# A change to a kernel

A Trainium2 kernel in raw Bass. Each change is traced through the code before it is run; then its result is given, and at the end why.

## The inputs

From the reference program:

~~~python
D_MODEL = 1024
BATCH = 1
SEQ = 256
DEPTH = 2
DEC_BATCH = 1
DEC_SEQ = 32
PAST_LEN = 256
CHUNK = 64
D_RNN = D_MODEL
RNN_BLOCKS = 16
RNN_BW = D_RNN // RNN_BLOCKS
CONV_W = 4
RG_C = 8.0
HEAD_DIM = 64
N_Q_HEADS = D_MODEL // HEAD_DIM
N_KV_HEADS = 2
GQA = N_Q_HEADS // N_KV_HEADS
WINDOW = 128
WIN_CHUNKS = WINDOW // CHUNK
ROPE_THETA = 10000.0
N_EXPERTS = 64
TOP_K = 8
N_GROUPS = 8
TOPK_GROUPS = 4
D_EXPERT = 256
D_SHARED = 256
ROUTED_SCALE = 2.5
MOE_BLOCK = 128
DN_ALPHA = (2 * DEPTH) ** 0.25
DN_BETA = (8 * DEPTH) ** -0.25
LN_EPS = 1e-5
Q_OFF = D_RNN
K_OFF = Q_OFF + N_Q_HEADS * HEAD_DIM
V_OFF = K_OFF + N_KV_HEADS * HEAD_DIM
GR_OFF = V_OFF + N_KV_HEADS * HEAD_DIM
GA_OFF = GR_OFF + D_MODEL
IN_COLS = GA_OFF + D_MODEL
kernel_name = 'hawk_swa_moe_streaming_step'
~~~

The reference program's inputs, by name, type and shape:

~~~text
x_prompt: float32 [1, 256, 1024]
x_sample: float32 [1, 32, 1024]
cache_k: float32 [2, 1, 128, 2, 64]
cache_v: float32 [2, 1, 128, 2, 64]
state_h: float32 [2, 1, 1024]
state_conv: float32 [2, 1, 3, 1024]
w_in: float32 [2, 1024, 4352]
conv_w: float32 [2, 4, 1024]
conv_b: float32 [2, 1024]
w_a: float32 [2, 16, 64, 64]
b_a: float32 [2, 1024]
w_x: float32 [2, 16, 64, 64]
b_x: float32 [2, 1024]
a_param: float32 [2, 1024]
sinks: float32 [2, 16]
w_br_rnn: float32 [2, 1024, 1024]
w_br_attn: float32 [2, 1024, 1024]
w_out: float32 [2, 1024, 1024]
ln1_g: float32 [2, 1024]
ln1_b: float32 [2, 1024]
w_router: float32 [2, 1024, 64]
e_bias: float32 [2, 64]
w1: float32 [2, 64, 1024, 256]
w3: float32 [2, 64, 1024, 256]
w2: float32 [2, 64, 256, 1024]
ws1: float32 [2, 1024, 256]
ws3: float32 [2, 1024, 256]
ws2: float32 [2, 256, 1024]
ln2_g: float32 [2, 1024]
ln2_b: float32 [2, 1024]
~~~

## The kernel

This version passes the check below. Parts that the changes do not touch are left out, as marked.

~~~python
from contextlib import ExitStack
import concourse.bass as bass
from concourse import mybir
F32 = mybir.dt.float32
F32R = mybir.dt.float32r
I32 = mybir.dt.int32
ALU = mybir.AluOpType
ACT = mybir.ActivationFunctionType
AX_X = mybir.AxisListType.X
P = 128
D = 1024
KC = D // P
TP, TS = 256, 32
T = TP + TS
TOK = [(0, 128), (128, 128), (256, 32)]
NT = len(TOK)
# ... lines 17 to 21 left out
NE, TOPK, NG, TOPG = 64, 8, 8, 4
EPG = NE // NG
DE = 256
ME = DE // P
ROUTED_SCALE = 2.5
SCALE = HD ** -0.5
WIN = 128
# ... lines 29 to 31 left out
Q_OFF, K_OFF = D, 2 * D
V_OFF = K_OFF + NKV * HD
GR_OFF = V_OFF + NKV * HD
# ... lines 35 to 40 stand in the diff
XC = (CONV_W - 1) + TP + (CONV_W - 1) + TS
US = TP + (CONV_W - 1)
U = US + TS
V_CW, V_CB, V_BA, V_BX, V_AP, V_G1, V_B1, V_G2, V_B2, V_H0, V_CS = 0, 4, 5, 6, 7, 8, 9, 10, 11, 12, 13
NV = 16
CONSTS = dict(ident=P, upper=P, ones=P, mask=3 * P, cos=T, sin=T, iota=QUAD * CAP, pads=4, thr=MAX_ROUNDS - 1, valid=NT, blank=NT)
C_AT, _n = {}, 0
for _k, _w in CONSTS.items():
    C_AT[_k] = _n
    _n += _w
# ... lines 51 to 65 stand in the diff
SLOT_INC = [sum(16 * DMAS.get(PIECES[d][0], 1) for d in range(s, ND, RING)) for s in range(RING)]
VECTOR_DMAS, CACHED_DMAS = 11, 6
EXPERTS_AFTER = (D_G, D_G + 2, D_G + 4, D_ROUTER + 2, D_ROUTER + 2, D_ROUTER + 2)
GATES_AHEAD = ((0, 1), (2, 3), (4,))
GATES_WITH = ((5, 6), (7,), (8,), (9, 10), (11,), (12, 13), (14,), (15,))
H_WITH = 2
# ... lines 72 to 77 stand in the diff
    with ExitStack() as ctx:
        def sb(name, shape, dt=F32, scope=ctx):
            return scope.enter_context(nc.sbuf_tensor(name, shape, dt))
        def sem(name):
            return ctx.enter_context(nc.semaphore(name))
# ... lines 83 to 85 left out
        ps = ctx.enter_context(nc.psum_tensor("ps", [P, 8, 512], F32))
        cst = sb("cst", [P, NCONST])
        C = {k: cst[:, C_AT[k]:C_AT[k] + w] for k, w in CONSTS.items()}
        ident = C["ident"]
# ... lines 90 to 93 left out
        xT = sb("xT", [P, KC, T])
        prm_all = sb("prm_all", [P, depth, NV * KC])
        gperm_all = sb("gperm_all", [P, depth, 2, KC])
        ebias_all = sb("ebias_all", [P, depth, NE])
        sink_all = sb("sink_all", [P, depth, NQ])
        kcT_all = sb("kcT_all", [P, depth, WIN])
        vc_all = sb("vc_all", [P, depth, NKV * HD])
        sinkP = sb("sinkP", [P, depth, KC, 2, 2])
        sinkS = sb("sinkS", [P, depth, 2, 2])
        c8 = sb("c8", [P, 2, depth, KC])
        stats_of = sb("stats_of", [P, NT, 2, 6])
        mv = sb("mv", [P, NT, 2])
        gate = sb("gate", [P, NT, NE])
        rank = sb("rank", [P, NT, NE])
        rounds = sb("rounds", [P, 2], I32)
        small = sb("small", [P, 4, depth, KC])
# ... lines 110 to 115 left out
        qT = sb("qT", [P, KC, T], scope=s1)
# ... lines 117 to 119 left out
        S = sb("S", [P, 2, 2, 3 * P], scope=s1)
        PTa = sb("PTa", [P, 2, 2, 3 * P], scope=s1)
        kT = sb("kT", [P, T], scope=s1)
# ... lines 123 to 143 left out
        tok = sb("tok", [P, NT, D], scope=s2a)
# ... lines 145 to 152 left out
        rt = sb("rt", [P, NT, NE], scope=s2b)
        rt2 = sb("rt2", [P, NT, NE], scope=s2b)
# ... lines 155 to 160 left out
        sel = sb("sel", [P, NT, NE], scope=s2b)
        score = sb("score", [P, NT, NE], scope=s2b)
# ... lines 163 to 166 left out
        yh = sb("yh", [P, 2, D], F32R, scope=s2)
        yl = sb("yl", [P, 2, D], F32R, scope=s2)
# ... lines 169 to 174 stand in the diff
        whi = parts[:, 0:2 * _w].rearrange("p (b x) -> p b x", b=2)
        o_hi, m_hi, h_hi = (parts[:, 2 * _w + j * _t:2 * _w + (j + 1) * _t].rearrange("p (c t) -> p c t", c=KC) for j in range(3))
# ... lines 177 to 182 left out
        rows_ready = sem("rows_ready")
        rows_kept = sem("rows_kept")
# ... lines 185 to 196 left out
        z_ready = [sem(f"z_ready{b}") for b in range(2)]
        z_free = [sem(f"z_free{b}") for b in range(2)]
# ... lines 199 to 207 left out
        q_ready = sem("q_ready")
# ... lines 209 to 236 left out
        tok_act = sem("tok_act")
        tok_dve = sem("tok_dve")
        y_rows = sem("y_rows")
        var_ready = sem("var_ready")
        dev_ready = sem("dev_ready")
# ... lines 242 to 247 stand in the diff
        sel_ready = sem("sel_ready")
# ... lines 249 to 271 left out
        wait_carried = {e.engine: sem(f"wait_carried{i}") for i, e in enumerate((nc.sync, nc.gpsimd, nc.tensor, nc.scalar, nc.vector))}
# ... lines 273 to 284 stand in the diff
                eng.wait_ge(br_rnn_ready if kind == "br_rnn" else br_ready, L * KC + 2 * ((d - D_BR) // 2) + 2)
                return
# ... lines 287 to 293 stand in the diff
                return
            eng.wait_ge(z_ready[i % 2], z_count(L, i) + 1)
        def carry_wait(eng):
            eng.sem_inc(wait_carried[eng.engine], 1)
        @block.sync
        def _(sp):
            sp.dma_start(cst[:, 0:P], inp["consts"][:, 0:P]).then_inc(ident_in, 16)
            xp = inp["x_prompt"].rearrange("b (t p) d -> p (b t) d", p=P)
            sp.dma_start(tok[:, 0:2, :], xp).then_inc(x_in, 16)
            sp.dma_start(tok[0:TS, 2, :], inp["x_sample"].rearrange("b t d -> (b t) d")).then_inc(x_in, 16)
            sp.dma_start(cst[:, P:NCONST], inp["consts"][:, P:NCONST]).then_inc(consts_in, 16)
            def load_piece(L, d):
                kind, at = PIECES[d]
# ... lines 307 to 312 left out
                elif L > 0:
                    sp.wait_ge(z_ready[1], Z_FIRST + L * Z_HALF - (Z_N - Z_SH2 - KC) // 2)
                if kind == "q":
                    for c in range(2):
                        for g in range(2):
                            x = Q_OFF + (g * KC + 2 * at + c) * HD
                            sp.dma_start(full[:, :, c * P + g * HD:c * P + g * HD + HD], rows(inp["w_in"])[:, :, x:x + HD])\
                                .then_inc(s, 16)
                elif kind == "br_attn":
                    w = inp["w_br_attn"][bass.ds(L, 1)].rearrange("l (g k p) c -> g p (l k) c", g=2, p=HD)
                    for g in range(2):
                        sp.dma_start(full[g * HD:g * HD + HD, :, :], w[g, :, :, at:at + 256]).then_inc(s, 16)
                elif kind == "router":
                    dst = slot[:, 0:KC * NE].rearrange("p (k c) -> p k c", k=KC)
                    sp.dma_start(dst, rows(inp["w_router"])).then_inc(s, 16)
                elif kind == "s2":
                    dst = slot.rearrange("p (m c) -> p m c", m=ME)
                    sp.dma_start(dst, rows(inp["ws2"])).then_inc(s, 16)
                else:
                    w = {"in": "w_in", "br_rnn": "w_br_rnn", "out": "w_out", "s1": "ws1", "s3": "ws3"}[kind]
                    sp.dma_start(full, rows(inp[w])[:, :, at:at + 256]).then_inc(s, 16)
            def load_w13(L, i, es):
                for e in es:
                    at = L * NE + i * QUAD + e
# ... lines 337 to 339 left out
            def load_w2(L, i, u):
                for e in (2 * u, 2 * u + 1):
                    at = L * NE + i * QUAD + e
                    src = inp["w2"].rearrange("l e (m p) c -> (l e) p m c", p=P)[bass.ds(at, 1)]
                    dst = experts[:, e, 2, :].rearrange("p (m c) -> p m c", m=ME)
                    sp.dma_start(dst, src.rearrange("o p m c -> p (o m) c")).then_inc(w2_in[e], 16)
# ... lines 346 to 370 left out
        def _(pool):
            pool.dma_start(raw[:, 1, :, :], inp["cache_k"].rearrange("l b t g d -> (b t) l (g d)")).then_inc(cached_in, 16)
# ... lines 373 to 378 left out
            for L in range(depth):
                for b in range(2):
                    pool.wait_ge(z_free[b], Z_FIRST + L * Z_HALF)
# ... lines 382 to 385 left out
                for j, w in enumerate(("w_x", "w_a")):
# ... lines 387 to 389 left out
                pool.wait_ge(z_free[Z_V % 2], z_count(L, Z_V) + 1)
# ... lines 391 to 410 left out
            pool.dma_start(yp, tok[:, 0:2, :]).then_inc(y_stored, 16)
            pool.dma_start(out["y_sample"].rearrange("b t d -> (b t) d"), tok[0:TS, 2, :]).then_inc(y_stored, 16)
            pool.wait_ge(y_stored, 32)
        @block.tensor
# ... lines 415 to 422 stand in the diff
                    last = mm(bank[:, 0:n], w[:, k, col:col + P], rhs(k), start=k == 0, stop=k == KC - 1)
                return last
            def over_parts(L, bank, d, col, hi, lo, ready=None):
# ... lines 426 to 428 left out
                for k in range(KC):
# ... lines 430 to 433 left out
                    mm(bank[:, 0:T], w_hi[:, k, col:col + P], hi[:, k, :], start=k == 0, stop=False)
                    mm(bank[:, 0:T], w_hi[:, k, col:col + P], lo[:, k, :], start=False, stop=False)
                    last = mm(bank[:, 0:T], w_lo[:, k, col:col + P], hi[:, k, :], start=False, stop=k == KC - 1)
                return last
            def piece(L, d):
# ... lines 439 to 447 stand in the diff
                    for h in range(2):
# ... lines 449 to 461 stand in the diff
            last.then_inc(rows_ready, 1)
            pe.wait_ge(consts_in, 16)
            done = pe.alloc_register("quads_done")
            rounds_reg = pe.alloc_register("rounds")
            pe.reg_mov(done, 0)
            for L in range(depth):
                xk = lambda k: xT[:, k, :]
                for b in range(2):
                    pe.wait_ge(z_free[b], Z_FIRST + L * Z_HALF)
                for m in range(KC):
# ... lines 472 to 481 stand in the diff
                w = dense[:, D_KV % RING, :].rearrange("p (k c) -> p k c", k=KC)
                for t, (at, n) in enumerate(TOK):
# ... lines 484 to 489 stand in the diff
                    for j in range(2):
                        bank = bank_of(L, Z_LRU + 2 * c + j)
                        mm(bank[:, 0:U], wax[:, j, c, :], u_[:, c, :], start=True, stop=True).then_inc(z_ready[j], 1)
                def gate_chunks(ms):
                    for m in ms:
                        if m % 2 == 0:
                            piece(L, D_G + m // 2)
                        over_features(bank_of(L, Z_GATE + m), D_G + m // 2, m % 2 * P, xk, T).then_inc(z_ready[m % 2], 1)
                def pair_scores(c):
# ... lines 499 to 502 left out
                    for h in range(2):
                        lo, hi = h * HD, h * HD + HD
                        mm(ps[:, 2 + h, 0:TP], qT[lo:hi, c, P:TP], kT[lo:hi, 0:TP], start=True, stop=True)
                        last = mm(ps[:, 2 + h, TP:TP + P], qT[lo:hi, c, 0:P], kT[lo:hi, 0:P], start=True, stop=True)
                    last.then_inc(s_scores, 1)
                pe.wait_ge(q_ready, L * (KC + 1) + KC + 1)
                transpose(ps[:, 7, 0:P], kT[:, TP - WIN:TP], ident)
                transpose(ps[0:TS, 7, P:2 * P], kT[:, TP:T], ident).then_inc(out_rows, 1)
                for h in range(2):
                    lo, hi = h * HD, h * HD + HD
                    for a in range(2):
                        for i in range(4):
                            q = qT[lo:hi, 4 * a + i, TP:T]
                            o = ps[32 * i:32 * i + 32, 2 + h, a * 160:a * 160 + 160]
                            mm(o[:, 0:WIN], q, kcT_all[lo:hi, L, :], start=True, stop=True)
                            last = mm(o[:, WIN:WIN + TS], q, kT[lo:hi, TP:T], start=True, stop=True)
# ... lines 519 to 521 left out
                for h in range(2):
                    for a in range(2):
                        p = S[:, 0, h, a * 160:a * 160 + 160]
                        transpose(ps[:, 4 + h, a * P:a * P + P], p[:, 0:WIN], ident)
# ... lines 526 to 529 left out
                pe.wait_ge(z_free[Z_V % 2], z_count(L, Z_V) + 1)
# ... lines 531 to 541 left out
                def pair_output(c):
# ... lines 543 to 545 left out
                    for h in range(2):
# ... lines 547 to 550 left out
                        last = mm(ps[lo:hi, 6, 0:P], v[:, 0, lo:hi], pt[:, 2 * P:3 * P], start=True, stop=True)
                    last.then_inc(s_o, 1)
                for c in range(KC):
# ... lines 554 to 564 left out
                    for h in range(2):
                        for k in range(3):
                            last = transpose(ps[:, 4 + h, k * P:k * P + P], S[:, c % 2, h, k * P:k * P + P], ident)
# ... lines 568 to 572 left out
                transpose(ps[0:8 * KC, 7, 0:P], st[:, :, :].rearrange("p v c -> p (v c)"), ident).then_inc(out_rows, 1)
                pe.wait_ge(h_ready, L + 1)
                for j in range(KC // 2):
                    for i, (hi, lo, sig) in enumerate(((h_hi, h_lo, br_rnn_ready), (o_hi, o_lo, br_ready))):
                        if j == 0 and i == 1:
                            pe.wait_ge(o_lo_ready, L + 1)
                        for m in (2 * j, 2 * j + 1):
                            if m >= 2 and i == 0:
                                pe.wait_ge(br_used, L * KC + m - 1)
                            over_parts(L, ps[:, 2 + 2 * i + m % 2, :], D_BR + 2 * j + i, m % 2 * P, hi, lo).then_inc(sig, 1)
                for m in range(KC):
                    ready = (lambda k: pe.wait_ge(m_lo_ready, L * KC + k + 1)) if m == 0 else None
                    over_parts(L, bank_of(L, Z_OUT + m), D_OUT + m // 2, m % 2 * P, m_hi, m_lo, ready).then_inc(z_ready[m % 2], 1)
                for b in range(2):
# ... lines 587 to 602 stand in the diff
                    for m in range(ME):
                        last = over_features(ps[:, 4 + 2 * j + m, :], D_ROUTER + 1 + j, m * P, xk, T)
# ... lines 605 to 607 left out
                for t in range(NT):
                    o = ps[:, 3, t * NE:t * NE + NE]
                    for x in range(t):
                        mm(o, C["ones"], sel[:, x, :], start=x == 0, stop=False)
                    mm(o, C["upper"], sel[:, t, :], start=t == 0, stop=True)
                for t in range(NT):
                    last = mm(ps[:, 3, NT * NE:(NT + 1) * NE], C["ones"], sel[:, t, :], start=t == 0, stop=t == NT - 1)
                last.then_inc(ranks, 1)
                shared_up(1)
                def shared_down():
                    d = D_ROUTER + 3
                    piece(L, d)
                    pe.wait_ge(sh_hid, (L + 1) * 2)
                    w = dense[:, d % RING, :].rearrange("p (m c) -> p m c", m=ME)
                    for c in range(KC):
                        bank = bank_of(L, Z_SH2 + c)
                        for m in range(ME):
                            last = mm(bank[:, 0:T], w[:, m, c * P:c * P + P], hs[:, m, :], start=m == 0, stop=m == ME - 1)
                        last.then_inc(z_ready[c % 2], 1)
                    for b in range(2):
                        pe.wait_ge(z_free[b], z_count(L, Z_SH2 + KC))
# ... lines 629 to 677 left out
                def combine(n, cs=range(KC)):
                    pe.wait_ge(ohT_ready, FREE + n * 2 + 2)
                    pe.wait_ge(yl_ready, FREE + n * 4 + 4)
                    for c in cs:
# ... lines 682 to 684 left out
                        for u in range(2):
                            mm(o, yh[:, u, c * P:c * P + P], ohT[:, u, :], start=u == 0, stop=False)
                            last = mm(o, yl[:, u, c * P:c * P + P], ohT[:, u, :], start=False, stop=u == 1)
                        last.then_inc(c_full, 1)
                def quad(n, first=False, last=False):
                    if not first:
# ... lines 691 to 693 left out
                    if not first:
# ... lines 695 to 705 left out
                def round_of(q, meanwhile=None):
# ... lines 707 to 710 left out
                    quad(q, first=True)
                    with pe.Fori(1, NQUAD - 1) as i:
                        quad(q + i)
                    quad(q + (NQUAD - 1), last=True)
# ... lines 715 to 720 stand in the diff
                pe.reg_mov(rounds_reg, nr)
                with pe.If_ne(rounds_reg, 1), pe.Fori(1, nr):
# ... lines 723 to 728 stand in the diff
            for b in range(2):
                pe.wait_ge(z_free[b], Z_FIRST + depth * Z_HALF)
            to_tokens(xT)
        @block.scalar
        def _(act):
            activation = nc.scalar.activation
            act.sem_inc(hidT_ready, FREE)
            def rows_of(w, at, n):
                act.dma_start(raw[at * KC:(at + n) * KC, 0, :, :], w).then_inc(vectors_in, 16)
            rows_of(inp["conv_w"].rearrange("l j (c p) -> (j c) l p", p=P), V_CW, CONV_W)
            for at, name in ((V_CB, "conv_b"), (V_BA, "b_a"), (V_BX, "b_x"), (V_AP, "a_param"), (V_G1, "ln1_g"),
                             (V_B1, "ln1_b"), (V_G2, "ln2_g"), (V_B2, "ln2_b")):
                rows_of(inp[name].rearrange("l (c p) -> c l p", p=P), at, 1)
            rows_of(inp["state_h"].rearrange("l b (c p) -> (b c) l p", p=P), V_H0, 1)
# ... lines 743 to 752 stand in the diff
                if f >= 2:
                    wait_piece_used(act, L, SPLIT[f - 2])
                for h in range(2):
                    x = slice(h * KC * P, (h + 1) * KC * P)
                    activation(whi[:, f % 2, x], dense[:, d % RING, x], ACT.Copy).then_inc(whi_ready, 1)
            def norm_rows(L, k):
                def root(t):
                    n = TOK[t][1]
# ... lines 761 to 763 left out
                for t, (at, n) in enumerate(TOK):
# ... lines 765 to 767 left out
                    for h in range(2) if t < NT - 1 else (1,):
                        last = activation(tok[0:n, t, 512 * h:512 * h + 512], ps[0:n, 2 + 2 * t + h, :], ACT.Identity,
                                          bias=mv[0:n, t, 0:1], scale=mv[0:n, t, 1:2])
# ... lines 771 to 777 stand in the diff
            rounds_reg = act.alloc_register("rounds")
# ... lines 779 to 781 left out
            act.wait_ge(rows_kept, 2)
            for L in range(depth):
                for m in range(KC):
                    bank = z_item(L, Z_RNN + m)
                    activation(B1[:, m, CONV_W - 1:CONV_W - 1 + TP], bank[:, 0:TP], ACT.Copy)
                    activation(B1[:, m, XC - TS:XC], bank[:, TP:T], ACT.Copy).then_inc(z_free[m % 2], 1)
                bank = z_item(L, Z_V)
                activation(v[:, 0:2, :], bank[:, 0:2 * P].rearrange("p (t c) -> p t c", t=2), ACT.Copy)
                activation(v[0:TS, 2, :], bank[0:TS, 2 * P:3 * P], ACT.Copy).then_inc(z_free[Z_V % 2], 1)
                for c in range(KC):
                    for j, (dst, b) in enumerate(((gx_, V_BX), (gl_, V_BA))):
                        bank = z_item(L, Z_LRU + 2 * c + j)
                        activation(dst[:, c, :], bank[:, 0:U], ACT.Sigmoid, bias=prm_all[:, L, b * KC + c:b * KC + c + 1])\
                            .then_inc(z_free[j], 1)
                def keep_gates(ms):
                    for m in ms:
                        bank = z_item(L, Z_GATE + m)
                        dst = gr_s[:, m, :] if m < KC else ga_s[:, m - KC, :]
                        activation(dst, bank[:, 0:T], ACT.Tanh, scale=0.5).then_inc(z_free[m % 2], 1)
# ... lines 801 to 808 left out
                act.wait_ge(z_free[1], z_count(L, Z_LRU + 2 * KC))
# ... lines 810 to 828 left out
                def exponentials(c):
                    w = c % 2
                    act.wait_ge(s_max, L * (KC + 1) + c + 2)
                    for b, (lo, hi) in enumerate(((0, TP), (TP, TP + P))):
# ... lines 833 to 838 left out
                for c in range(KC):
                    n = L * (KC + 1) + c + 1
                    w = c % 2
                    if c == H_WITH:
                        act.wait_ge(h_scan, L + 1)
                        activation(h_hi[:, :, 0:TP], gl_[:, :, 0:TP], ACT.Copy)
                        activation(h_hi[:, :, TP:T], gl_[:, :, US:U], ACT.Copy).then_inc(h_hi_ready, 1)
# ... lines 846 to 853 left out
                    activation(PTa[:, w, 0, :], ps[:, 4, 0:3 * P], ACT.Copy)
                    activation(PTa[:, w, 1, :], ps[:, 5, 0:3 * P], ACT.Copy).then_inc(s_pT_kept, 1)
# ... lines 856 to 858 left out
                activation(o_hi[:, :, :], qT[:, :, :], ACT.Copy).then_inc(o_hi_ready, 1)
                for j in range(KC // 2):
                    high_parts(L, 2 * j + 2)
                    for m in (2 * j, 2 * j + 1):
                        act.wait_ge(br_used, L * KC + m + 1)
                        activation(m_hi[:, m, :], mT[:, m, :], ACT.Copy).then_inc(m_hi_ready, 1)
                    high_parts(L, 2 * j + 3)
                high_parts(L, 10)
# ... lines 867 to 882 stand in the diff
                    activation(hs[:, m, :], ps[:, 4 + m, 0:T], ACT.Silu).then_inc(sh_silu, 1)
# ... lines 884 to 896 left out
                def keep_hidden(n, u):
# ... lines 898 to 900 left out
                    activation(hidT[:, :, :].rearrange("p m s -> p (m s)"), ps[:, 2, 0:ME * P], ACT.Copy).then_inc(hidT_ready, 1)
# ... lines 902 to 935 left out
                norm_back(L, V_G2, V_B2, Z_FILL2)
            for t, (at, n) in enumerate(TOK):
                act.wait_ge(tok_ps, (2 * depth + 0) * 2 * NT + 2 * t + 2)
                activation(tok[0:n, t, 512:D], ps[0:n, 3 + 2 * t, :], ACT.Copy).then_inc(y_rows, 1)
        @block.vector
        def _(dve):
            V = nc.vector
            steps = [0]
            def link(ins, plain=False):
# ... lines 945 to 947 left out
                if plain:
# ... lines 949 to 960 stand in the diff
            dve.wait_ge(rows_kept, 2)
            dve.wait_ge(consts_in, 16)
            ap = prm_all[:, :, V_AP * KC:V_AP * KC + KC]
            e, s_, s2_, p_ = (small[:, j, :, :] for j in range(4))
            link(V.tensor_scalar(e, ap, -1.0, None, ALU.mult))
            V.tensor_tensor(e, e, ap, ALU.min).then_inc(neg_abs, 1)
            def decay_rates():
                dve.wait_ge(exp_abs, 1)
                link(V.tensor_scalar(s2_, e, 2.0, None, ALU.add))
                link(V.reciprocal(s2_, s2_))
                link(V.tensor_tensor(s_, e, s2_, ALU.mult))
                link(V.tensor_tensor(s2_, s_, s_, ALU.mult))
                link(V.tensor_scalar(p_, s2_, 1.0 / 17, 1.0 / 15, ALU.mult, ALU.add))
                for k in (13, 11, 9, 7, 5, 3, 1):
                    link(V.tensor_tensor(p_, p_, s2_, ALU.mult))
                    link(V.tensor_scalar(p_, p_, 1.0 / k, None, ALU.add))
                link(V.scalar_tensor_tensor(p_, p_, 2.0, s_, ALU.mult, ALU.mult))
                link(V.tensor_scalar(s_, ap, -1.0, 0.0, ALU.mult, ALU.max))
                link(V.tensor_tensor(p_, p_, s_, ALU.add))
                V.tensor_scalar(c8[:, 0, :, :], p_, -RG_C, None, ALU.mult)
                V.tensor_scalar(c8[:, 1, :, :], p_, RG_C, None, ALU.mult).then_inc(decay_set, 1)
            def sink_tables():
                dve.wait_ge(cached_in, CACHED_DMAS * 16)
                for l in range(depth):
                    sk = sink_all[:, l, :].rearrange("p (h c) -> p c h", h=2)
                    V.tensor_copy(sinkP[:, l, :, 0, :], sk)
                    last = V.tensor_copy(sinkP[:, l, :, 1, :], sk)
                link(last)
                for l in range(depth):
                    for i in range(4):
                        x = slice(32 * i, 32 * i + 32)
                        last = V.tensor_copy(sinkS[x, l, :, :], sinkP[x, l, i:KC:4, 0, :].rearrange("p a h -> p h a"))
                link(last)
# ... lines 994 to 999 left out
            def stats(L, k, eps):
# ... lines 1001 to 1018 left out
                for t, (at, n) in enumerate(TOK):
                    moments(t, n)
                    if t > 0:
                        deviation(t - 1, TOK[t - 1][1])
                t, n = NT - 1, TOK[-1][1]
                deviation(t, n)
                dve.wait_ge(norm_set, (2 * L + k + 1) * NT)
                V.tensor_scalar(tok[0:n, t, 0:512], ps[0:n, 2 + 2 * t, :], mv[0:n, t, 1:2], mv[0:n, t, 0:1],
# ... lines 1027 to 1033 stand in the diff
            rounds_reg = dve.alloc_register("rounds")
            dve.reg_mov(done, 0)
            for L in range(depth):
                for b in range(2):
                    dve.wait_ge(z_free[b], Z_FIRST + L * Z_HALF)
                prm = prm_all[:, L, :]
# ... lines 1040 to 1042 left out
                for c in range(KC):
                    dve.wait_ge(z_free[c % 2], z_count(L, Z_RNN + c) + 1)
# ... lines 1045 to 1049 left out
                        if j < CONV_W - 1:
                            link(last)
# ... lines 1052 to 1064 stand in the diff
                        a, b = 32 * x, 32 * (x ^ 1)
                        last = V.tensor_tensor(rot[a:a + 32, :], bank[b:b + 32, 0:T], C["sin"][b:b + 32, :], ALU.mult)
# ... lines 1067 to 1073 stand in the diff
                def soften(w, sinks, n):
# ... lines 1075 to 1078 left out
                def normalise(w, parts, n):
# ... lines 1080 to 1083 left out
                    for x, s in enumerate(parts):
# ... lines 1085 to 1093 left out
                for b in range(2):
                    dve.wait_ge(z_free[b], z_count(L, Z_LRU + 2 * KC))
# ... lines 1096 to 1126 left out
                def keep_output(c):
                    dve.wait_ge(s_o, L * (KC + 1) + c + 2)
                    V.tensor_copy(qT[:, c, 0:TP], ps[:, 6, 0:TP]).then_inc(o_ready, 1)
                dve.wait_ge(s_o, L * (KC + 1) + 1)
                V.tensor_copy(qT[:, :, TP:T], ps[:, 6, 0:KC * TS].rearrange("p (c t) -> p c t", c=KC)).then_inc(o_ready, 1)
# ... lines 1132 to 1150 left out
                V.tensor_tensor(o_lo[:, :, :], qT[:, :, :], as_f(o_hi[:, :, :]), ALU.subtract).then_inc(o_lo_ready, 1)
                dve.wait_ge(out_rows, 2 * L + 2)
                V.tensor_copy(st_rows[0:8 * KC, :], ps[0:8 * KC, 7, 0:P]).then_inc(out_kept, 1)
                dve.wait_ge(z_free[0], z_count(L, Z_OUT))
                dve.wait_ge(z_free[1], z_count(L, Z_OUT))
# ... lines 1156 to 1171 left out
                for m in range(KC):
                    bank = z_item(L, Z_OUT + m)
                    V.scalar_tensor_tensor(yP[:, m, :], xT[:, m, :], 2.0 * alpha, bank[:, 0:T], ALU.mult, ALU.add)\
                        .then_inc(z_free[m % 2], 1)
                    if m == 1 or m == 3:
                        low_parts(L, 10 + m // 2)
                stats(L, 0, 4.0 * LN_EPS)
                dve.wait_ge(kv_stored, (L + 1) * 64)
# ... lines 1180 to 1192 stand in the diff
                dve.wait_ge(score_ready, L + 1)
                link(V.tensor_tensor(rt[:, :, :], score[:, :, :], b3(ebias_all[:, L, :], NE), ALU.add), plain=True)
# ... lines 1195 to 1220 left out
                V.tensor_tensor(sel[:, :, :], rt2[:, :, :], valid.to_broadcast((P, NT, NE)), ALU.mult).then_inc(sel_ready, 1)
                dve.wait_ge(sel_ready, L + 1)
                link(V.tensor_tensor(gate[:, :, :], score[:, :, :], sel[:, :, :], ALU.mult))
                link(V.tensor_reduce(rs[:, 0:NT], gate[:, :, :], AX_X, ALU.add))
                link(V.tensor_tensor(rs[:, 0:NT], rs[:, 0:NT], C["blank"], ALU.add))
# ... lines 1226 to 1231 stand in the diff
                link(V.tensor_scalar(rank[:, :, :], rank[:, :, :], -1.0, None, ALU.add))
                link(V.tensor_copy(rank[TS:2 * TS, NT - 1, :], rank[0:TS, NT - 1, :]))
# ... lines 1234 to 1262 left out
                def add_output(n):
                    dve.wait_ge(c_added, FREE + n * KC)
                    for c in range(KC):
                        dve.wait_ge(c_full, FREE + n * KC + (c + 1))
                        V.tensor_tensor(ffT[:, c, :], ps[:, SWAP[c % len(SWAP)], 0:T], ffT[:, c, :], ALU.add).then_inc(c_added, 1)
# ... lines 1268 to 1281 left out
                def meanwhile():
# ... lines 1283 to 1292 left out
                    for c in range(KC):
                        bank = z_item(L, Z_SH2 + c)
                        V.scalar_tensor_tensor(ffT[:, c, :], xT[:, c, :], alpha, bank[:, 0:T], ALU.mult, ALU.add)\
                            .then_inc(z_free[c % 2], 1)
                    for b in range(2):
                        dve.wait_ge(z_free[b], z_count(L, Z_SH2 + KC))
# ... lines 1299 to 1321 left out
            for t, (at, n) in enumerate(TOK):
                dve.wait_ge(tok_ps, 2 * depth * 2 * NT + 2 * t + 1)
                V.tensor_copy(tok[0:n, t, 0:512], ps[0:n, 2 + 2 * t, :]).then_inc(y_rows, 1)
# ... lines 1325 to 1350 left out
def kernel(**inputs):
# ... lines 1352 to 1356 left out
    depth = arrays["w_in"].shape[0]
# ... lines 1358 to 1367 left out
~~~

## The check

Each version is built for the chip and then run in the instruction-level simulator with its race detector on. The run must end, and the outputs must be finite and agree with the reference within bounds. A version can fail by a data race, a semaphore race, a deadlock, NaN or inf, wrong values, a read of memory that it has not written, or a refusal by the build. The simulator fills memory that was never written with NaN and refuses most reads of bytes that still belong to an earlier tile.

## Change 1, to the kernel above

~~~diff
--- before.py
+++ after.py
@@ -35,6 +35,7 @@
 GA_OFF = GR_OFF + D
 CAP = 64
 SWAP = (0, 1, 5, 6)
+FILL = (0, 1, 4, 5, 6, 7, 2, 3)
 QUAD = 4
 NQUAD = NE // QUAD
 MAX_ROUNDS = -(-T // CAP)
@@ -51,15 +52,16 @@
 NCONST = _n
 BIG = 1.0e30
 MARK = -3.0e38
-Z_RNN, Z_Q, Z_K, Z_V, Z_LRU, Z_GATE, Z_OUT, Z_FILL1, Z_SH2, Z_FILL2, Z_N = 0, 8, 16, 17, 18, 34, 50, 58, 66, 74, 82
+Z_RNN, Z_K, Z_V, Z_Q, Z_LRU, Z_GATE, Z_OUT, Z_FILL1, Z_SH2, Z_FILL2, Z_N = 0, 8, 9, 10, 18, 34, 50, 58, 66, 74, 82
+Z_DEEP = 6
 Z_HALF = Z_N // 2
 Z_FIRST = KC // 2
-PIECES = ([("in", 256 * j) for j in range(4)] + [("q", j) for j in range(4)] + [("in", K_OFF)]
+PIECES = ([("in", 256 * j) for j in range(4)] + [("in", K_OFF)] + [("q", j) for j in range(4)]
           + [("in", GR_OFF + 256 * j) for j in range(8)]
           + [(n, 256 * j) for j in range(4) for n in ("br_rnn", "br_attn")]
           + [("out", 256 * j) for j in range(4)] + [("router", 0), ("s1", 0), ("s3", 0), ("s2", 0)])
 ND = len(PIECES)
-D_IN, D_Q, D_KV, D_G, D_BR, D_OUT, D_ROUTER = 0, 4, 8, 9, 17, 25, 29
+D_IN, D_KV, D_Q, D_G, D_BR, D_OUT, D_ROUTER = 0, 4, 5, 9, 17, 25, 29
 RING = 3
 SPLIT = list(range(D_BR, D_ROUTER))
 DMAS = {"q": 4, "br_attn": 2}
@@ -72,6 +74,8 @@
 FREE = 1
 def piece_landed(L, d):
     return L * SLOT_INC[d % RING] + sum(16 * DMAS.get(PIECES[x][0], 1) for x in range(d % RING, d + 1, RING))
+def z_bank(i):
+    return i % Z_DEEP if i < Z_LRU else i % 2
 def z_count(L, i):
     return Z_FIRST + L * Z_HALF + i // 2
 def build(nc, inp, out, depth, alpha):
@@ -169,6 +173,7 @@
         gsl = sb("gsl", [P, 2], scope=s2)
         ffT = sb("ffT", [P, KC, T], scope=s2)
         s2.close()
+        lgT = ffT[:, 0, :]
         raw = B1f[:, 0:2 * depth * P].rearrange("p (k l c) -> p k l c", k=2, l=depth)
         parts = parts_r[:, 6 * KC * DE:12 * KC * DE]
         _w, _t = KC * 256, KC * T
@@ -242,6 +247,8 @@
         norm_set = sem("norm_set")
         xh_ready = sem("xh_ready")
         xl_ready = sem("xl_ready")
+        logits_T = sem("logits_T")
+        logits_kept = sem("logits_kept")
         logits = sem("logits")
         score_clear = sem("score_clear")
         score_ready = sem("score_ready")
@@ -273,12 +280,12 @@
         block = ctx.enter_context(nc.Block())
         def wait_piece_used(eng, L, d):
             kind, at = PIECES[d]
-            if d < D_Q:
+            if d < D_KV:
                 i = Z_RNN + 2 * d + 1
-            elif d < D_KV:
-                i = Z_Q + 2 * (d - D_Q) + 1
             elif d == D_KV:
                 i = Z_V
+            elif d < D_G:
+                i = Z_Q + 2 * (d - D_Q) + 1
             elif d < D_BR:
                 i = Z_GATE + 2 * (d - D_G) + 1
             elif d < D_OUT:
@@ -287,7 +294,7 @@
             elif d < D_ROUTER:
                 i = Z_OUT + 2 * (d - D_OUT) + 1
             elif kind == "router":
-                eng.wait_ge(logits, L + 1)
+                eng.wait_ge(logits_T, L + 1)
                 return
             else:
                 eng.wait_ge(sh_ready, L * 2 + (1 if kind == "s1" else 2))
@@ -415,8 +422,11 @@
         def _(pe):
             mm, transpose = nc.tensor.matmul, nc.tensor.transpose
             def bank_of(L, i):
-                pe.wait_ge(z_free[i % 2], z_count(L, i))
-                return ps[:, i % 2, :]
+                if Z_DEEP <= i < Z_LRU:
+                    pe.wait_ge(z_free[i % 2], z_count(L, i - Z_DEEP) + 1)
+                elif i >= Z_LRU:
+                    pe.wait_ge(z_free[i % 2], z_count(L, i))
+                return ps[:, z_bank(i), :]
             def over_features(bank, d, col, rhs, n):
                 w = dense[:, d % RING, :].rearrange("p (k c) -> p k c", k=KC)
                 for k in range(KC):
@@ -439,9 +449,10 @@
                 pe.wait_ge(dense_in[d % RING], piece_landed(L, d))
             def fill_xT(wait):
                 for c in range(KC):
-                    wait(c)
+                    if c < 2:
+                        wait(c)
                     for t, (at, n) in enumerate(TOK):
-                        last = transpose(ps[:, c % 2, at:at + n], tok[0:n, t, c * P:c * P + P], ident[0:n, 0:n])
+                        last = transpose(ps[:, FILL[c], at:at + n], tok[0:n, t, c * P:c * P + P], ident[0:n, 0:n])
                     last.then_inc(z_ready[c % 2], 1)
             def to_tokens(src):
                 for t, (at, n) in enumerate(TOK):
@@ -449,13 +460,18 @@
                         for c in range(4):
                             last = transpose(ps[0:n, 2 + 2 * t + h, c * P:c * P + P], src[:, 4 * h + c, at:at + n], ident)
                         last.then_inc(tok_ps, 1)
+            def keep_clock(bank, n):
+                for _ in range(n):
+                    mm(ps[:, bank, :], ident, cst[:, 0:512], start=True, stop=True)
             for s in (w13_done, w2_done, c_full, ohT_full, hid_turned, xg_full):
                 pe.sem_inc(s, FREE)
             pe.wait_ge(ident_in, 16)
             pe.wait_ge(x_in, 32)
-            fill_xT(lambda c: pe.wait_ge(z_free[c % 2], c // 2) if c >= 2 else None)
+            fill_xT(lambda c: None)
             pe.wait_ge(vectors_in, VECTOR_DMAS * 16)
             pe.wait_ge(cached_in, CACHED_DMAS * 16)
+            for b in range(2):
+                pe.wait_ge(z_free[b], Z_FIRST)
             for l in range(depth):
                 transpose(ps[:, 2, l * P:l * P + P], raw[:, 0, l, :], ident)
                 last = transpose(ps[:, 3, l * P:l * P + P], raw[:, 1, l, :], ident)
@@ -472,10 +488,6 @@
                     if m % 2 == 0:
                         piece(L, D_IN + m // 2)
                     over_features(bank_of(L, Z_RNN + m), D_IN + m // 2, m % 2 * P, xk, T).then_inc(z_ready[m % 2], 1)
-                for c in range(KC):
-                    if c % 2 == 0:
-                        piece(L, D_Q + c // 2)
-                    over_features(bank_of(L, Z_Q + c), D_Q + c // 2, c % 2 * P, xk, T).then_inc(z_ready[c % 2], 1)
                 piece(L, D_KV)
                 over_features(bank_of(L, Z_K), D_KV, 0, xk, T).then_inc(z_ready[Z_K % 2], 1)
                 bank = bank_of(L, Z_V)
@@ -484,6 +496,10 @@
                     for k in range(KC):
                         last = mm(bank[0:n, t * P:t * P + P], xT[:, k, at:at + n], w[:, k, P:2 * P], start=k == 0, stop=k == KC - 1)
                 last.then_inc(z_ready[Z_V % 2], 1)
+                for c in range(KC):
+                    if c % 2 == 0:
+                        piece(L, D_Q + c // 2)
+                    over_features(bank_of(L, Z_Q + c), D_Q + c // 2, c % 2 * P, xk, T).then_inc(z_ready[c % 2], 1)
                 pe.wait_ge(wax_in, (L + 1) * 64)
                 for c in range(KC):
                     pe.wait_ge(u_ready, L * KC + c + 1)
@@ -587,16 +603,19 @@
                     pe.wait_ge(z_free[b], z_count(L, Z_OUT + KC))
                 pe.wait_ge(out_kept, 2 * L + 2)
                 to_tokens(yP)
+                keep_clock(0, 6)
                 pe.wait_ge(tok_act, (2 * L + 1) * NT)
                 pe.wait_ge(tok_dve, 2 * L + 1)
                 fill_xT(lambda c: bank_of(L, Z_FILL1 + c))
                 piece(L, D_ROUTER)
-                for b in range(2):
-                    pe.wait_ge(z_free[b], z_count(L, Z_FILL1 + KC))
                 w = dense[:, D_ROUTER % RING, 0:KC * NE].rearrange("p (k c) -> p k c", k=KC)
+                for k in range(KC):
+                    pe.wait_ge(z_free[k % 2], z_count(L, Z_FILL1 + k) + 1)
+                    last = mm(ps[0:NE, 0, 0:T], w[:, k, :], xT[:, k, :], start=k == 0, stop=k == KC - 1)
+                last.then_inc(logits_T, 1)
+                pe.wait_ge(logits_kept, L + 1)
                 for t, (at, n) in enumerate(TOK):
-                    for k in range(KC):
-                        last = mm(ps[0:n, 2, t * NE:t * NE + NE], xT[:, k, at:at + n], w[:, k, :], start=k == 0, stop=k == KC - 1)
+                    last = transpose(ps[0:n, 2, t * NE:t * NE + NE], lgT[0:NE, at:at + n], ident[0:NE, 0:NE])
                 last.then_inc(logits, 1)
                 def shared_up(j):
                     piece(L, D_ROUTER + 1 + j)
@@ -715,6 +734,7 @@
                     combine(q + (NQUAD - 1))
                     pe.reg_add(done, done, NQUAD)
                 round_of(pe.snap(done), meanwhile=shared_down)
+                keep_clock(2, 3)
                 pe.wait_ge(rounds_set, L + 1)
                 carry_wait(pe)
                 nr = pe.value_load(rounds[0:1, 0:1], min_val=1, max_val=MAX_ROUNDS)
@@ -723,6 +743,7 @@
                     round_of(pe.snap(done))
                 pe.wait_ge(c_added, FREE + pe.snap(done) * KC)
                 to_tokens(ffT)
+                keep_clock(0, 4)
                 pe.wait_ge(tok_act, (2 * L + 2) * NT)
                 pe.wait_ge(tok_dve, 2 * L + 2)
                 fill_xT(lambda c: bank_of(L, Z_FILL2 + c))
@@ -743,10 +764,10 @@
             rows_of(inp["state_conv"].rearrange("l b j (c p) -> (b j c) l p", p=P), V_CS, CONV_W - 1)
             def z_item(L, i):
                 act.wait_ge(z_ready[i % 2], z_count(L, i) + 1)
-                return ps[:, i % 2, :]
+                return ps[:, z_bank(i), :]
             for c in range(0, KC, 2):
                 act.wait_ge(z_ready[0], c // 2 + 1)
-                activation(xT[:, c, :], ps[:, 0, 0:T], ACT.Copy).then_inc(z_free[0], 1)
+                activation(xT[:, c, :], ps[:, FILL[c], 0:T], ACT.Copy).then_inc(z_free[0], 1)
             def high_parts(L, f):
                 d = SPLIT[f]
                 act.wait_ge(dense_in[d % RING], piece_landed(L, d))
@@ -771,7 +792,8 @@
                     last.then_inc(tok_act, 1)
             def norm_back(L, g, b, first):
                 for c in range(0, KC, 2):
-                    bank = z_item(L, first + c)
+                    act.wait_ge(z_ready[0], z_count(L, first + c) + 1)
+                    bank = ps[:, FILL[c], :]
                     activation(xT[:, c, :], bank[:, 0:T], ACT.Identity, bias=prm_all[:, L, b * KC + c:b * KC + c + 1],
                                scale=prm_all[:, L, g * KC + c:g * KC + c + 1]).then_inc(z_free[0], 1)
             done = act.alloc_register("quads_done")
@@ -867,16 +889,19 @@
                 high_parts(L, 11)
                 norm_rows(L, 0)
                 norm_back(L, V_G1, V_B1, Z_FILL1)
-                for t, (at, n) in enumerate(TOK):
-                    act.wait_ge(tok_act, (2 * L) * NT + (t + 1))
-                    if t == NT - 1:
-                        act.wait_ge(tok_dve, 2 * L + 1)
+                def keep_high(t):
+                    n = TOK[t][1]
                     activation(xh[0:n, t, :].rearrange("p (k f) -> p f k", k=KC),
                                tok[0:n, t, :].rearrange("p (f k) -> p f k", k=KC), ACT.Copy).then_inc(xh_ready, 1)
+                act.wait_ge(tok_act, (2 * L + 1) * NT)
+                act.wait_ge(tok_dve, 2 * L + 1)
+                keep_high(0)
+                keep_high(1)
                 act.wait_ge(logits, L + 1)
                 act.wait_ge(score_clear, L + 1)
                 activation(score[:, 0:2, :], ps[:, 2, 0:2 * NE].rearrange("p (t e) -> p t e", t=2), ACT.Sigmoid)
                 activation(score[0:TS, 2, :], ps[0:TS, 2, 2 * NE:3 * NE], ACT.Sigmoid).then_inc(score_ready, 1)
+                keep_high(2)
                 act.wait_ge(kv_stored, (L + 1) * 64)
                 act.wait_ge(sh_ready, L * 2 + 1)
                 for m in range(ME):
@@ -949,12 +974,12 @@
                     carry_wait(dve)
             def z_item(L, i):
                 dve.wait_ge(z_ready[i % 2], z_count(L, i) + 1)
-                return ps[:, i % 2, :]
+                return ps[:, z_bank(i), :]
             for s in (hid_ready, yl_ready, ohT_ready, c_added):
                 dve.sem_inc(s, FREE)
             for c in range(1, KC, 2):
                 dve.wait_ge(z_ready[1], c // 2 + 1)
-                V.tensor_copy(xT[:, c, :], ps[:, 1, 0:T]).then_inc(z_free[1], 1)
+                V.tensor_copy(xT[:, c, :], ps[:, FILL[c], 0:T]).then_inc(z_free[1], 1)
             dve.wait_ge(rows_ready, 1)
             V.tensor_copy(prm_all[:, :, :], ps[:, 2, 0:depth * P].rearrange("p (l c) -> p l c", l=depth)).then_inc(rows_kept, 1)
             V.tensor_copy(kcT_all[:, :, :], ps[:, 3, 0:depth * P].rearrange("p (l c) -> p l c", l=depth)).then_inc(rows_kept, 1)
@@ -1027,7 +1052,8 @@
                                 ALU.mult, ALU.add).then_inc(tok_dve, 1)
             def norm_back(L, g, b, first):
                 for c in range(1, KC, 2):
-                    bank = z_item(L, first + c)
+                    dve.wait_ge(z_ready[1], z_count(L, first + c) + 1)
+                    bank = ps[:, FILL[c], :]
                     V.tensor_scalar(xT[:, c, :], bank[:, 0:T], prm_all[:, L, g * KC + c:g * KC + c + 1],
                                     prm_all[:, L, b * KC + c:b * KC + c + 1], ALU.mult, ALU.add).then_inc(z_free[1], 1)
             done = dve.alloc_register("quads_done")
@@ -1052,13 +1078,12 @@
                     last.then_inc(u_ready, 1)
                 V.tensor_copy(st[:, 2:5, :], B1[:, :, TP:TP + 3].rearrange("p c j -> p j c"))
                 V.tensor_copy(st[:, 5:8, :], B1[:, :, XC - 3:XC].rearrange("p c j -> p j c")).then_inc(xc_used, 1)
-                if L == 0:
-                    decay_rates()
-                    sink_tables()
                 rot = tmp[:, :, :].rearrange("p a t -> p (a t)")[:, 0:T]
-                for c in range(KC + 1):
-                    i = Z_Q + c
-                    dst = qT[:, c, :] if c < KC else kT[:, :]
+                for c in range(-1, KC):
+                    i = Z_Q + c if c >= 0 else Z_K
+                    dst = qT[:, c, :] if c >= 0 else kT[:, :]
+                    if c == 0:
+                        dve.wait_ge(z_free[Z_V % 2], z_count(L, Z_V) + 1)
                     bank = z_item(L, i)
                     V.tensor_tensor(dst, bank[:, 0:T], C["cos"], ALU.mult)
                     for x in range(4):
@@ -1067,7 +1092,10 @@
                     last.then_inc(z_free[i % 2], 1)
                     dve.wait_ge(z_free[i % 2], z_count(L, i) + 1)
                     V.tensor_tensor(dst, dst, rot, ALU.add).then_inc(q_ready, 1)
-                    dve.wait_ge(q_ready, L * (KC + 1) + c + 1)
+                    dve.wait_ge(q_ready, L * (KC + 1) + c + 2)
+                if L == 0:
+                    decay_rates()
+                    sink_tables()
                 dve.wait_ge(out_rows, 2 * L + 1)
                 V.tensor_copy(k_rows[:, 0, :], ps[:, 7, 0:P])
                 V.tensor_copy(k_rows[0:TS, 1, :], ps[0:TS, 7, P:2 * P]).then_inc(out_kept, 1)
@@ -1180,13 +1208,18 @@
                 V.memset(score[:, 2, :], 0.0).then_inc(score_clear, 1)
                 V.memset(xh[2 * TS:P, NT - 1, :].bitcast(F32), 0.0)
                 norm_back(L, V_G1, V_B1, Z_FILL1)
-                for t, (at, n) in enumerate(TOK):
+                def keep_low(t):
+                    n = TOK[t][1]
                     dve.wait_ge(xh_ready, L * NT + t + 1)
                     low = xl[:, t, :] if t < NT - 1 else xh[TS:2 * TS, t, :]
                     V.tensor_tensor(low.rearrange("p (k f) -> p f k", k=KC),
                                     tok[0:n, t, :].rearrange("p (f k) -> p f k", k=KC),
                                     xh[0:n, t, :].bitcast(F32).rearrange("p (k f) -> p f k", k=KC), ALU.subtract)\
                         .then_inc(xl_ready, 1)
+                keep_low(0)
+                dve.wait_ge(logits_T, L + 1)
+                V.tensor_copy(lgT[0:NE, :], ps[0:NE, 0, 0:T]).then_inc(logits_kept, 1)
+                keep_low(1)
                 b3 = lambda x, k: x.rearrange("p (o k) -> p o k", o=1).to_broadcast((P, NT, k))
                 V.tensor_copy(gsp[:, :, 8:12], b3(C["pads"], 4))
                 V.tensor_copy(tr[:, :, 4:8], b3(C["pads"], 4))
@@ -1226,6 +1259,7 @@
                 link(V.reciprocal(rs[:, 0:NT], rs[:, 0:NT]))
                 rb = rs[:, 0:NT].rearrange("p (t o) -> p t o", o=1).to_broadcast((P, NT, NE))
                 V.scalar_tensor_tensor(gate[:, :, :], gate[:, :, :], ROUTED_SCALE, rb, ALU.mult, ALU.mult).then_inc(gate_ready, 1)
+                keep_low(2)
                 dve.wait_ge(ranks, L + 1)
                 link(V.scalar_tensor_tensor(rank[:, :, :], ps[:, 3, 0:NT * NE].rearrange("p (t e) -> p t e", t=NT), 1.0,
                                             sel[:, :, :], ALU.add, ALU.mult))
~~~

### Trace

1. The hunks in order.
- Constants: `FILL` names eight PSUM banks for the xT fill.
- Item map: `Z_K, Z_V` move ahead of `Z_Q`; `Z_DEEP = 6`; `PIECES` and `D_KV, D_Q` follow.
- `z_bank`: items 0..17 use banks `i % 6`, later ones `i % 2`.
- `lgT = ffT[:, 0, :]`; semaphores `logits_T`, `logits_kept`.
- `wait_piece_used`: K/V before q; router by `logits_T`.
- PE `bank_of`: no wait for items 0..5, a wait on item i-6 for 6..17, the old wait after.
- PE `fill_xT`: bank `FILL[c]`, `wait(c)` only for c<2. `keep_clock` is new.
- PE start: plain fill; waits on both `z_free` before the row transposes into banks 2, 3.
- PE layer: q pieces after K/V; transposed router product in bank 0, transposes into bank 2; three `keep_clock` calls.
- ACT: `FILL` banks in the copies; `keep_high` split.
- DVE: same banks; rotary loop from c=-1; `decay_rates`, `sink_tables` later; `keep_low` split, lgT copy.

2. Item and piece numbering. K is 8, V is 9, Q is 10..17, LRU 18: contiguous. Pieces: in 0..3, KV 4, q 5..8, gates from 9. `piece_landed` and `SLOT_INC` are computed from `PIECES`, so the four-DMA q pieces count themselves. In `wait_piece_used`, d=4 gives `Z_V`=9, issued on PE after K; d=5 gives item 11, the second chunk of that piece; d=8 gives 17. Consistent.

3. Reuse inside the deep ring. Items 0..5 write banks 0..5. Item 6 (bank 0) waits `z_free[0]` >= 4+41L+0+1, item 0's release. Item 8 (K, bank 2) waits for item 2; item 11 (bank 5) waits `z_free[1]` for item 5; item 17 (bank 5) for item 11. Item 18 returns to bank 0 and waits `z_free[0]` >= 4+41L+9, all even items below it. The ring orders its own accesses from item 6 on.

4. What protects banks 2..5 for items 2..5, which now have no wait? For L=1, PE passes `pe.wait_ge(z_free[b], Z_FIRST + L * Z_HALF)`, which covers the FILL2 releases of banks 4,5,6,7,2,3. For L=0 the same wait is 4, met by the releases of the start fill. But after that fill PE writes banks 2 and 3 again:
`transpose(ps[:, 2, l * P:l * P + P], raw[:, 0, l, :], ident)` and `last = transpose(ps[:, 3, ...], raw[:, 1, l, :], ident)`, then `last.then_inc(rows_ready, 1)`.
DVE reads them: `dve.wait_ge(rows_ready, 1)`, `V.tensor_copy(prm_all..., ps[:, 2, 0:depth * P]...)...then_inc(rows_kept, 1)`, and the kcT copy from bank 3. With depth 2 each reads columns 0..255. The release of these banks is `rows_kept`.

5. Does PE wait on that release? After `rows_ready` it meets, in unbroken printed order: `pe.wait_ge(consts_in, 16)`, register operations, `pe.wait_ge(z_free[b], Z_FIRST)` for L=0, then the m loop.
- The `z_free` value 4 comes from the start fill; DVE's copies of it precede its wait on `rows_ready`, so this says nothing about the row copies.
- m=0: `piece(L, 0)` waits `dense_in[0]`; bank 0.
- m=1: bank 1.
- m=2: `piece(L, 1)` waits `dense_in[1]`; `bank_of(0, 2)` takes neither branch; the matmul writes `ps[:, 2, 0:288]`.
- m=3: bank 3, likewise.

No wait here is met by an increment that follows DVE's row copies. ACT has `act.wait_ge(rows_kept, 2)` before its first item, but PE needs no ACT release before item 6. In the old code items 0..17 stayed in banks 0 and 1, so this ordering was not needed.

6. Could `dense_in` carry it? Pieces 0 and 1 at L=0 are first fills of ring slots. Lines 307 to 312, the start of `load_piece`, are left out; the shown continuation is `elif L > 0`, a branch that does not run at L=0. No printed line makes SP wait on `rows_kept`. PE's write at m=2 is therefore unordered with DVE's read of bank 2, same columns, partitions 0..127. The Trainium skill's PSUM page states that TensorE and VectorE on one bank and quadrant at once collide, and says to semaphore-guard PSUM by bank and quadrant. Sixteen earlier matmuls make it unlikely that they meet in time, but nothing orders them.

7. Fills inside a layer. `fill_xT(lambda c: bank_of(L, Z_FILL1 + c))` waits for banks 0 and 1 at c=0,1. Banks 4,5,6,7,2,3 were read by the row norms; `tok_act` (2L+1)*3 and `tok_dve` 2L+1 precede the fill. ACT takes even c (banks 0,4,6,2), DVE odd c (1,5,7,3), matching `FILL`. Closed by those two waits.

8. Router. k=0 waits `z_free[0]` for FILL1 item 0, releasing bank 0 and xT chunk 0; k=7 waits `z_free[1]` for item 7. The output is 64 partitions by 288 fp32, under one bank. DVE copies after `logits_T`; PE waits `logits_kept`, so `lgT[0:NE]` is written before the transposes read it, and bank 0 has been read before `Z_SH2` reuses it. Bank 2's fill chunk 6 is released by the k=6 wait. ffT is rewritten only at `Z_SH2`, after DVE has passed `score_ready`, which follows `logits`. What shared bytes lgT has with other scopes depends on left-out allocation lines.

9. Is there a cycle among ACT, DVE and PE? ACT does `keep_high(0)` and `(1)`, then waits `logits`; DVE `keep_low(0)` needs `xh_ready` 3L+1, then `logits_T`, which PE raises without `xl_ready` on a printed line; PE transposes after `logits_kept`. `keep_high(2)` follows the sigmoids, and `keep_low(2)` follows the gate arithmetic. No cycle shows.

10. `keep_clock`. Bank 0 with 6 comes after both `z_free` waits for the OUT items; bank 0 with 4 comes after the `c_added` wait; cst columns 0..511 are covered by `consts_in`. Bank 2 with 3 follows the last `combine`, and `keep_hidden`'s read of bank 2 feeds hidT to that quad's down product. That product's own lines are left out, but `combine` waits `yl_ready` for all four parts.

11. Rotary loop. c=-1 handles K: dst kT, bank 2, `q_ready` waits 9L+1; c=7 waits 9L+9, agreeing with PE's `L * (KC + 1) + KC + 1`. `dve.wait_ge(z_free[Z_V % 2], z_count(L, Z_V) + 1)` orders ACT's release of V before DVE's increments of `z_free[1]` from item 11, so that semaphore keeps one order. `decay_rates` and `sink_tables` still run before the attention work.

12. Weighing. The one fault found on printed lines is at L=0: items 2 and 3 overwrite banks 2 and 3 while DVE's copies into `prm_all` and `kcT_all` are held back only by `rows_ready`. The missing order exists on every schedule, and it comes early in the run. The values would probably survive in time, so the race detector should speak first. The bank 2 filler and the lgT alias are lesser doubts. Forecast: a data race on PSUM.

Verdict before the run: it fails with a data race (chance of passing: 12 in 100).

### Result

The version failed with a data race.

~~~text
PsumBankConflict: PSUM bank conflict (core 0): PE WRITE(ps) and the earlier DVE READ(ps) both use PSUM bank 2, partitions 0-31, and nothing orders them: the earlier instruction is DVE instruction #5 and engine PE is only synchronized with DVE instructions through #4.
Prior Instruction I-7561 : DVE TensorCopy wait:S[rows_ready]>=1 out=[dt.float32@prm_all_set:[[256, 128], [1, 256]]] in=[dt.float32@ps_set+1024:[[4096, 128], [1, 256]]]  update:S[rows_kept]++1
Current Instruction I-540 :  PE Matmult wait:S[dense_in1]>=16 out=[dt.float32@ps_set+1024:[[4096, 128], [1, 288]]] in=[dt.float32@xT_set:[[2304, 128], [1, 288]], dt.float32@dense_set+2048:[[6144, 128], [1, 128]]] start_tensor_calc=True stop_tensor_calc=False tile_size=(128, 128) tile_position=(0, 0) 
~~~

## Trying a fix

Steps 4 to 6 found this: DVE instruction #5, reading `ps_set+1024` until `rows_kept`, meets item 2's PE write after `dense_in1`; #4 ends the start fill. PE must wait for `rows_kept` at 2, covering banks 2 and 3. No other printed ring entry lacks its release.

~~~diff
--- before.py
+++ after.py
@@ -477,4 +477,5 @@
                 last = transpose(ps[:, 3, l * P:l * P + P], raw[:, 1, l, :], ident)
             last.then_inc(rows_ready, 1)
+            pe.wait_ge(rows_kept, 2)
             pe.wait_ge(consts_in, 16)
             done = pe.alloc_register("quads_done")
~~~

Both row copies end before PE starts the layers, so items 2 and 3 follow them. DVE's copies need only `rows_ready`, already raised, so no cycle arises, and exactly two increments meet the count. Items 4 and 5 stay covered by the start fill. The remaining risk is a fault hidden behind this early one: the `lgT` alias, the bank 2 filler or the later `keep_low(2)`, each touching left-out lines. A pass is more likely than not. Chance of passing: 80 in 100.

The patched version passed the check.

The pass confirms the cause: with PE held until both row copies have ended, the detector has nothing left to report (the patched version was not run on a chip). The patch cures the fault and keeps the whole change. It gives up an overlap: items 0 and 1 of layer 0 now wait too, though banks 0 and 1 need no such order. The same wait before item 2 at L=0 would hold back only the ring's later items.

## Why change 1 failed

The deciding rule is the Trainium skill's PSUM page: a TensorE write and a VectorE read in one bank and quadrant at once collide. Before the change, banks 2 and 3 were next written behind `q_ready`, which DVE raises after its own wait for the row copies. If the two met in time on a chip, the page gives the error `PSUM_COLLISION` and mostly wrong data for the reader (not run).

The trace in hindsight. The forecast was right, and steps 4 and 5 decided it. One detail of step 10 is loose: the DMA that raises `consts_in` loads only columns 128 and up of `cst`, while columns 0 to 127 arrive with `ident_in`; PE waits on both, so the step's conclusion stands. Step 6 rested on the left-out start of `load_piece`; the message settles it, since PE, having waited on `dense_in1`, still knows DVE only through #4. Step 8 (the lgT alias) and step 10 (the bank 2 filler) rested partly on left-out lines; both stand unchanged in the patched version, so the check raises nothing against them, which settles nothing about a chip.

To carry over. When a PSUM ring is deepened and its first items lose their wait, list every earlier use of the added banks, set-up code included, and find the wait, direct or through another engine, that puts the last read or write by each other engine before the new writer.
